# A change to a kernel

A Trainium2 kernel in Tile. Each change is traced through the code before it is run; then its result is given, and at the end why.

## The inputs

From the reference program:

~~~python
D_MODEL = 1024
BATCH = 1
SEQ = 512
DEPTH = 2
CHUNK = 64
N_BRANCH = 4
BRANCH_WIDTH = D_MODEL // N_BRANCH
RET_HEADS = 4
RET_DV = BRANCH_WIDTH // RET_HEADS
RET_DK = RET_DV // 2
ATT_HEADS = 4
ATT_DH = BRANCH_WIDTH // ATT_HEADS
ATT_LEFT_CHUNKS = 8
ATT_MAX_REL = 128
GLA_HEADS = 4
GLA_DV = BRANCH_WIDTH // GLA_HEADS
GLA_DK = GLA_DV // 2
GLA_GATE_RANK = 16
GLA_GATE_TAU = 16.0
S5_GROUP = 16
S5_GROUPS = BRANCH_WIDTH // S5_GROUP
S5_STATE = 64
D_FF = ((8 * D_MODEL // 3 + 255) // 256) * 256
DEEPNORM_ALPHA = (2.0 * DEPTH) ** 0.25
DEEPNORM_BETA = (8.0 * DEPTH) ** -0.25
LN_EPS = 1e-5
IN_SIZES = (
    RET_HEADS * RET_DK, RET_HEADS * RET_DK, RET_HEADS * RET_DV, RET_HEADS * RET_DV,
    ATT_HEADS * ATT_DH, ATT_HEADS * ATT_DH, ATT_HEADS * ATT_DH,
    GLA_HEADS * GLA_DK, GLA_HEADS * GLA_DK, GLA_HEADS * GLA_DV, GLA_HEADS * GLA_DV,
    GLA_GATE_RANK,
    BRANCH_WIDTH,
)
IN_WIDTH = sum(IN_SIZES)
~~~

The reference program's inputs, by name, type and shape:

~~~text
x: float32 [1, 512, 1024]
w_in: float32 [2, 1024, 2576]
gla_w_a: float32 [2, 16, 128]
gla_b_a: float32 [2, 128]
att_rel_bias: float32 [2, 4, 257]
s5_lambda_re: float32 [2, 16, 64]
s5_lambda_im: float32 [2, 16, 64]
s5_log_dt: float32 [2, 16]
s5_b_re: float32 [2, 16, 64, 16]
s5_b_im: float32 [2, 16, 64, 16]
s5_c_re: float32 [2, 16, 16, 64]
s5_c_im: float32 [2, 16, 16, 64]
s5_d: float32 [2, 256]
s5_w_glu: float32 [2, 256, 256]
s5_b_glu: float32 [2, 256]
w_gate: float32 [2, 4, 1024, 1024]
b_gate: float32 [2, 4, 1024]
w_branch: float32 [2, 4, 256, 1024]
w_out: float32 [2, 1024, 1024]
ln1_g: float32 [2, 1024]
ln1_b: float32 [2, 1024]
w_ffn_gate: float32 [2, 1024, 2816]
w_ffn_up: float32 [2, 1024, 2816]
w_ffn_down: float32 [2, 2816, 1024]
ln2_g: float32 [2, 1024]
ln2_b: float32 [2, 1024]
~~~

## The kernel

This version passes the check below. Parts that the changes do not touch are left out, as marked.

~~~python
import math
from contextlib import ExitStack
import numpy as np
import concourse.bass as bass
import concourse.tile as tile
from concourse import mybir
from concourse._compat import with_exitstack
F32 = mybir.dt.float32
F32R = mybir.dt.float32r
AF = mybir.ActivationFunctionType
ALU = mybir.AluOpType
AX = mybir.AxisListType
P = 128
S = 512
D = 1024
L = 2
NB = 4
CH = 64
NF = 22
DFF = NF * P
ALPHA = (2.0 * L) ** 0.25
EPS = 1e-5
TWO_PI = 2.0 * math.pi
MAGIC = 12582912.0
C_ID, C_PERM, C_M, C_MASK, C_IND, C_HALF = 0, 128, 256, 384, 640, 642
C_N = 644
S_BG, S_D, S_BGLU, S_LR, S_LI, S_LDT, S_FAR = 0, 32, 34, 36, 44, 52, 60
S_LN = 64
S_N = 96
BUFS = {"a": 53, "sg": 7, "acc": 8}
LAG = 1
CAP = 7
SPARE = 3.0
HOP = 0.15
LOAD = 5.0
class Pace:
    def __init__(self):
        self.at = {k: 0.0 for k in ("V", "G", "A", "T", "SP")}
        self.done = {}
        self.last = {}
        self.rings = {}
        self.ahead = False
    def cost(self, eng, name, out, ins):
        n = max(int(np.prod(x.shape[1:])) for x in [out, *ins])
        if eng == "T":
            n = int(np.prod(out.shape[1:]))
            return n * (0.4167e-3 if ins[0].dtype == F32R else 0.833e-3)
        if eng == "SP":
            return 0.05 + out.shape[0] * int(np.prod(out.shape[1:])) * 4 / 360e3
        if eng == "G":
            return 0.1 + n * (0.9e-3 if len(ins) == 0 else 2.1e-3)
        if eng == "A":
            return 0.06 + n * 0.88e-3
        psum = any(x.space == bass.MemoryType.PSUM for x in [out, *ins])
        return 0.068 + n * (0.52e-3 if name == "tensor_scalar" and not psum else 1.042e-3)
    def issue(self, eng, name, out, ins):
        c = self.cost(eng, name, out, ins)
        if self.ahead:
            self.at[eng] += c
            self.done[out.name] = self.at["T"], "T"
            return
        t = max([self.at[eng], self.last.get(("ring", out.name), 0.0)]
                + [self.when(x, eng) for x in ins])
        e = t + c
        self.at[eng] = t + 0.05 if eng == "SP" else e
        self.done[out.name] = e + (LOAD if eng == "SP" else 0.0), eng
        for x in [out, *ins]:
            self.last[x.name] = e
    def when(self, x, eng="T"):
        t, e = self.done.get(x.name, (0.0, eng))
        return t + (0.0 if e == eng else HOP)
    def ring(self, tag, bufs, x):
        r = self.rings.setdefault(tag, [])
        r.append(x.name)
        if len(r) > bufs:
            self.last["ring", x.name] = self.last.get(r[-1 - bufs], 0.0) + 0.15
    def ready(self, need):
        if callable(need):
            return need()
        return max([self.when(x) for x in need], default=0.0)
class Metered:
    def __init__(self, pace, key, eng):
        self.pace, self.key, self.eng = pace, key, eng
    def __getattr__(self, name):
        fn = getattr(self.eng, name)
        def call(out, *a, **kw):
            ins = [x for x in (*a, *kw.values()) if isinstance(x, bass.AP)]
            r = fn(out, *a, **kw)
            self.pace.issue(self.key, name, out, ins)
            return r
        return call
def bc(ap, shape):
    return ap.broadcast_to(shape)
@with_exitstack
def trunk_kernel(ctx: ExitStack, tc: tile.TileContext, xn, xt, wt, w2, wbr, wo, wgu, wdn,
                 cst, rot, dtab, par, nbias, wa, sb, sc, wglu, lng, lnb, out):
    nc = tc.nc
    pace = Pace()
    V, G, A, T, SP = (Metered(pace, *x) for x in (
        ("V", nc.vector), ("G", nc.gpsimd), ("A", nc.scalar), ("T", nc.tensor), ("SP", nc.sync)))
    def pool(name, bufs, **kw):
        return ctx.enter_context(tc.tile_pool(name=name, bufs=bufs, **kw))
    cp = pool("cp", 1)
    wp = pool("wp", 3)
    sm = pool("sm", 2)
    ap_ = pool("ap", 53)
    psm = pool("psm", 3, space=bass.MemoryType.PSUM)
    psx = pool("psx", 5, space=bass.MemoryType.PSUM)
    dr = pool("dr", 1, space=bass.MemoryType.DRAM)
    uid = [0]
    def nm(s):
        uid[0] += 1
        return f"{s}{uid[0]}"
    def slot(s, dt=F32, tag="a"):
        n = nm(s)
        return ap_.tile([P, 512], dt, tag=tag, name=n, bufs=BUFS[tag])
    def mm_ps(s):
        n = nm(s)
        x = psm.tile([P, 512], F32, tag="mm", name=n)
        pace.ring("mm", 3, x)
        return x
    def mx_ps(s):
        n = nm(s)
        x = psx.tile([P, 512], F32, tag="mx", name=n)
        pace.ring("mx", 5, x)
        return x
    def split(h, l, src):
        A.copy(h, src)
        V.tensor_tensor(l, src, h.bitcast(F32), ALU.subtract)
    def split_slots(s, src, tags=("a", "a")):
        h, l = slot(s + "h", F32R, tags[0]), slot(s + "l", F32R, tags[1])
        split(h, l, src)
        return h, l
    def three(pairs):
        (ah, al), (bh, bl) = pairs
        return ((ah, bh), (ah, bl), (al, bh))
    XH = cp.tile([P, 8, S], F32R, name="XH")
    XL = cp.tile([P, 8, S], F32R, name="XL")
    def load_x(k):
        r = slot("xr")
        SP.dma_start(r, xt[:, k, :])
        with tc.high_priority():
            split(XH[:, k, :], XL[:, k, :], r)
    ct = cp.tile([P, C_N], F32, name="ct")
    pt = cp.tile([P, L, S_N], F32, name="pt")
    ident = ct[:, C_ID:C_ID + P]
# ... lines 147 to 149 left out
    ind = ct[:, C_IND:C_IND + 2]
    mhalf = ct[:, C_HALF:C_HALF + 1]
    hb = cp.tile([P, L, 36], F32, name="hb")
    def s5_constants(l):
        NJ = 8
        def tt(o, a, b, op):
            V.tensor_tensor(o, a, b, op)
        def t8(s):
            return sm.tile([P, NJ], F32, tag=s, name=nm(s))
        mag, cfr, cfi = t8("mag"), t8("cfr"), t8("cfi")
        dt, ld, th = t8("dt"), t8("ld"), t8("th")
        lr, li = pt[:, l, S_LR:S_LR + 8], pt[:, l, S_LI:S_LI + 8]
        A.activation(dt, pt[:, l, S_LDT:S_LDT + 8], AF.Exp)
        tt(ld, lr, dt, ALU.mult)
        tt(th, li, dt, ALU.mult)
        A.activation(mag, ld, AF.Exp)
        n9 = 9 * NJ
        w = slot("s5w")
        thk, kf, kh, sn, t1, pr, pi = (w[:, n9 * i:n9 * i + n9] for i in range(7))
        for k in range(9):
            V.tensor_scalar(thk[:, NJ * k:NJ * k + NJ], th, float(2 ** k), None, ALU.mult)
# ... lines 171 to 174 left out
        V.tensor_scalar(kh, kh, -MAGIC * 4096.0, None, ALU.add)
        tt(kf, kf, kh, ALU.subtract)
        c1 = 6.28125
        c2 = float(np.float32(np.round((TWO_PI - c1) * 2 ** 21) / 2 ** 21))
        c3 = float(np.float32(TWO_PI - c1 - c2))
        for c in (c1, c2, c3):
            for kk in (kh, kf):
                V.scalar_tensor_tensor(thk, kk, -c, thk, ALU.mult, ALU.add)
        V.tensor_scalar(thk, thk, 3.1415925, -3.1415925, ALU.min, ALU.max)
        A.activation(pi, thk, AF.Sin)
        A.activation(sn, thk, AF.Sin, scale=0.5)
        tt(t1, sn, sn, ALU.mult)
        V.tensor_scalar(pr, t1, -2.0, 1.0, ALU.mult, ALU.add)
        nr, ni, den = t8("nr"), t8("ni"), t8("den")
        a1 = t1[:, 0:NJ]
# ... lines 190 to 207 left out
        for (er, ei, k0, lv) in ((*tabs[2:4], 0, 5), (*tabs[0:2], 5, 4)):
# ... lines 209 to 223 left out
    esp = dr.tile([8, 2, P, 512], F32, name="esp")
    def s5_table(j, tabs):
        v3 = lambda a: a.rearrange("p (a b) -> p a b", b=32)
        s3 = [P, 16, 32]
        er, ei, tm, tn = slot("er"), slot("ei"), slot("et"), slot("et")
        ar, ai = (bc(x[:, j, :].unsqueeze(2), s3) for x in tabs[0:2])
        br_, bi_ = (bc(x[:, j:j + 1, :], s3) for x in tabs[2:4])
        G.tensor_tensor(v3(er), ar, br_, ALU.mult)
        G.tensor_tensor(v3(tm), ai, bi_, ALU.mult)
        G.tensor_tensor(er, er, tm, ALU.subtract)
        G.tensor_tensor(v3(ei), ar, bi_, ALU.mult)
        G.tensor_tensor(v3(tn), ai, br_, ALU.mult)
        G.tensor_tensor(ei, ei, tn, ALU.add)
        return er, ei
    wdma = [None]
    def wload(src, n=1024, parts=1, between=None):
        r = wp.tile([P, 1024], F32, tag="wr", name=nm("wr"), bufs=2)
        pace.ahead = True
        h = wp.tile([P, 1024], F32R, tag="wh", name=nm("wh"))
        l = wp.tile([P, 1024], F32R, tag="wl", name=nm("wl"))
        for i in range(parts):
            c = slice(n // parts * i, n // parts * (i + 1))
            wdma[0] = SP.dma_start(r[:, c], src[:, c])
            with tc.high_priority():
                split(h[:, c], l[:, c], r[:, c])
            if between:
                between(i)
        pace.ahead = False
        return h, l
    def wload_s(src):
        hs, ls = [slot("wsh", F32R) for _ in range(2)], [slot("wsl", F32R) for _ in range(2)]
        r = wp.tile([P, 1024], F32, tag="wr", name=nm("wr"), bufs=2)
        pace.ahead = True
        SP.dma_start(r, src)
        with tc.high_priority():
            for i in range(2):
                split(hs[i], ls[i], r[:, 512 * i:512 * i + 512])
        pace.ahead = False
        return hs, ls
    def gemm_t(src, s, late=None):
        return gemm_ts([src], s, late)[0]
    def gemm_ts(srcs, s, late=None):
        wl = [wload(x) for x in srcs]
        pss = [mm_ps(s) for _ in srcs]
        for (t0, t1) in (((0, 256), (256, S)) if late else ((0, S),)):
            for i, ((h, l), ps) in enumerate(zip(wl, pss)):
                if late and t0 == 0 and i == len(wl) - 1:
                    late()
                n = 0
                for w, xx in ((h, XH), (h, XL), (l, XH)):
                    for k in range(8):
                        T.matmul(ps[:, t0:t1], w[:, P * k:P * k + P], xx[:, k, t0:t1],
                                 start=(n == 0), stop=(n == 23))
                        n += 1
        return pss
    def gemm_n(srcs, width, pre=None, late=None):
        pss = [mm_ps("gn") for _ in range(3)] + [mx_ps("gn")]
        ws = []
        def prod(c, t):
            h, l = ws[c]
            for kk in range(2):
                k = 2 * c + kk
                for j, (xx, w) in enumerate(((XH, h), (XL, h), (XH, l))):
                    T.matmul(pss[t][:, :width], xx[:, k, P * t:P * t + P],
                             w[:, kk * width:(kk + 1) * width],
                             start=(k == 0 and j == 0), stop=(k == 7 and j == 2))
        for c in range(4):
            ws.append(wload(srcs[c], 2 * width, 2, lambda i: pre(2 * c + i)) if pre else
                      wload(srcs[c], 2 * width))
            if late and c == 2:
                late()
            for t in range(3 if late and c < 3 else 4):
                prod(c, t)
            if late and c == 2:
                for c_ in range(3):
                    prod(c_, 3)
        return pss
    def layer_norm(l, w_, xh, pss, gt, bt, t, last):
        st = sm.tile([P, 2, 6], F32, tag="st", name=nm("st"))
        mv = sm.tile([P, 2], F32, tag="mv", name=nm("mv"))
        ve = sm.tile([P, 1], F32, tag="ve", name=nm("ve"))
        rs = sm.tile([P, 1], F32, tag="rs", name=nm("rs"))
        for h in range(2):
            V.scalar_tensor_tensor(xh[h], xh[h], ALPHA, pss[h], ALU.mult, ALU.add)
            V.bn_stats(st[:, h, :], xh[h])
        V.bn_aggr(mv, st)
        V.tensor_scalar(ve, mv[:, 1:2], EPS, None, ALU.add)
        power = G.tensor_tensor(rs, ve, mhalf, ALU.pow)
        if last and t == 3:
            for h in range(2):
                V.scalar_tensor_tensor(xh[h], xh[h], mv[:, 0:1], gt[h], ALU.subtract, ALU.mult)
            for h in range(2):
                V.scalar_tensor_tensor(xh[h], xh[h], rs, bt[h], ALU.mult, ALU.add)
                SP.dma_start(out[P * t:P * t + P, 512 * h:512 * h + 512], xh[h])
        elif last:
            nm_ = sm.tile([P, 1], F32, tag="nm", name=nm("nm"))
            V.scalar_tensor_tensor(nm_, mv[:, 0:1], -1.0, rs, ALU.mult, ALU.mult)
            for h, e in ((0, V), (1, G)):
                A.activation(xh[h], xh[h], AF.Identity, bias=nm_, scale=rs)
                e.tensor_tensor(xh[h], xh[h], gt[h], ALU.mult)
                e.tensor_tensor(xh[h], xh[h], bt[h], ALU.add)
                SP.dma_start(out[P * t:P * t + P, 512 * h:512 * h + 512], xh[h])
        else:
            for h in range(2):
                V.tensor_scalar(xh[h], xh[h], mv[:, 0:1], rs, ALU.subtract, ALU.mult)
        def rest():
            tp = [mx_ps("tp") for _ in range(2)]
            xf = [slot("xf") for _ in range(2)]
            for h in range(2):
                for k in range(4):
                    cols = slice(P * k, P * k + P)
                    T.transpose(tp[h][:, cols], xh[h][:, cols], ident)
            for h in range(2):
                for k in range(4):
                    cols = slice(P * k, P * k + P)
                    o = S_LN + 16 * w_ + 4 * h + k
                    g, b = pt[:, l, o:o + 1], pt[:, l, o + 8:o + 9]
                    if h and t == 3:
                        V.tensor_scalar(xf[h][:, cols], tp[h][:, cols], g, b, ALU.mult, ALU.add)
                    else:
                        A.activation(xf[h][:, cols], tp[h][:, cols], AF.Identity, bias=b, scale=g)
            for h in range(2):
                split(XH[:, 4 * h:4 * h + 4, P * t:P * t + P], XL[:, 4 * h:4 * h + 4, P * t:P * t + P],
                      xf[h].rearrange("p (k c) -> p k c", c=P))
        def rows():
            for h in range(2):
                G.tensor_tensor(xh[h], xh[h], gt[h], ALU.mult)
                G.tensor_tensor(xh[h], xh[h], bt[h], ALU.add)
        return rest, rows, power
    def proj_ln(l, w_, lh, ll, nk, wsrc, kl, ks, xh, gt, bt, last):
        pss = [[(mx_ps if 2 * t + h < 5 else mm_ps)("pj") for h in range(2)] for t in range(4)]
        ws = {}
        def prod(k, t, halves=(0, 1)):
            h_, l_ = ws[k]
            for j, (a, w) in enumerate(((lh[k], h_), (ll[k], h_), (lh[k], l_))):
                for h in halves:
                    T.matmul(pss[t][h], a[:, P * t:P * t + P], w[h],
                             start=(k == 0 and j == 0), stop=(k == nk - 1 and j == 2))
        def halved(x):
            return [x[:, 0:512], x[:, 512:1024]]
        for k in range(nk):
            ws[k] = (wload_s(wsrc[k]) if k >= nk - ks else
                     [halved(x) for x in wload(wsrc[k])])
            if k < nk - kl:
                for t in range(4):
                    prod(k, t)
        todo = []
        for t in range(4):
            for h in range(2):
                for k in range(nk - kl, nk):
                    prod(k, t, (h,))
            todo.append(layer_norm(l, w_, xh[t], pss[t], gt, bt, t, last))
            if t > 0 and not last:
                todo[t - 1][0]()
        def rows():
            with tc.issue_after(todo[3][2].ins):
                for x in todo:
                    x[1]()
        return todo[3][0], rows
    def ln_params(l, which):
        r = []
        for s, src in (("lg", lng), ("lb", lnb)):
            r.append([slot(s), slot(s)])
            for h in range(2):
                SP.dma_start(r[-1][h], bc(src[l, which][None, 512 * h:512 * h + 512], [P, 512]))
        return r
    def silu_of(ps):
        t, s = slot("st"), slot("sg")
        A.activation(t, ps, AF.Tanh, scale=0.5)
        V.scalar_tensor_tensor(s, t, 1.0, ps, ALU.add, ALU.mult)
        return s
    def head_norm(src, o):
        src3, o3, sh = (x.rearrange("p (a e) -> p a e", e=64) if x is not None else [P, 8, 64]
                        for x in (src, o, None))
        m = sm.tile([P, 8], F32, tag="hm", name=nm("hm"))
        v = sm.tile([P, 8], F32, tag="hv", name=nm("hv"))
        r = sm.tile([P, 8], F32, tag="hr", name=nm("hr"))
        q = slot("hq")
        V.tensor_reduce(m, src3, axis=AX.X, op=ALU.add)
        V.scalar_tensor_tensor(o3, bc(m.unsqueeze(2), sh), -1.0 / 64, src3, ALU.mult, ALU.add)
        A.activation(q, o, AF.Square)
        V.tensor_reduce(v, q.rearrange("p (a e) -> p a e", e=64), axis=AX.X, op=ALU.add)
        V.tensor_scalar(v, v, 1.0 / 64, EPS, ALU.mult, ALU.add)
        G.tensor_tensor(r, v, bc(mhalf, [P, 8]), ALU.pow)
        V.tensor_tensor(o3, o3, bc(r.unsqueeze(2), sh), ALU.mult)
    def attention(l, q, k, v, br):
        far = pt[:, l, S_FAR:S_FAR + 4]
        nbs, nbt, brs_, pr = [], [], [], {}
        for p in range(2):
            nb = slot("nb")
            nbt.append(nb)
            nbs.append(nb.rearrange("p (e c) -> p e c", e=2))
            SP.dma_start(nbs[p], nbias[l, :, 2 * p:2 * p + 2, :])
            brs_.append((slot("brh", F32R), slot("brl", F32R)))
        def scores(h, t):
            p, e = h // 2, h % 2
            rw = slice(64 * e, 64 * e + 64)
            w = P * (t + 1)
            ps = mx_ps("as")
            for j, (a, b) in enumerate(three((q[p], k[p]))):
                T.matmul(ps[:, :w], a[rw, P * t:P * t + P], b[rw, 0:w],
                         start=(j == 0), stop=(j == 2))
            x = slot("pp")
            lo = max(0, P * (t - 1))
            V.scalar_tensor_tensor(x[:, lo:w], ps[:, lo:w], 0.125,
                                   nbs[p][:, e, 256 - (w - lo):256], ALU.mult, ALU.add)
            if lo:
                A.activation(x[:, :lo], ps[:, :lo], AF.Identity, bias=far[:, h:h + 1], scale=0.125)
            m = sm.tile([P, 1], F32, tag="am", name=nm("am"), bufs=4)
            s = sm.tile([P, 1], F32, tag="as", name=nm("as"), bufs=4)
            V.tensor_reduce(m, x[:, :w], axis=AX.X, op=ALU.max, negate=True)
            A.activation(x[:, :w], x[:, :w], AF.Exp, bias=m, accum_out=s)
            V.reciprocal(s, s)
            V.tensor_scalar(x[:, :w], x[:, :w], s, None, ALU.mult)
            pr[h, t] = x
        def transposed(h, s_):
            w = S - P * s_
            ps = mx_ps("at")
            for t in range(s_, 4):
                T.transpose(ps[:, P * (t - s_):P * (t - s_) + P],
                            pr[h, t][:, P * s_:P * s_ + P], ident)
            h_, l_ = slot("pth", F32R), slot("ptl", F32R)
            split(h_[:, :w], l_[:, :w], ps[:, :w])
            return h_[:, :w], l_[:, :w]
        for t in range(4):
            yield [*q[0], *k[0], *nbt]
            scores(0, t)
        for h in range(4):
            p, e = h // 2, h % 2
            rw = slice(64 * e, 64 * e + 64)
            po, prev = mx_ps("ao"), None
            for s_ in range(5):
                cur = None
# ... lines 457 to 462 left out
                if prev:
                    yield prev
                    for j, (a, b) in enumerate(three((v[s_ - 1], prev))):
                        T.matmul(po[:, P * (s_ - 1):S], a[:, P * p:P * p + P], b,
                                 start=(s_ == 1 and j == 0), stop=(s_ == 4 and j == 2))
                prev = cur
            split(brs_[p][0][rw, :], brs_[p][1][rw, :], po[rw, :])
            if e:
                br[p] = brs_[p]
    def rotary(ps, ctab, stab, order):
        f = slot("rf")
        A.copy(f, ps)
        yield [f, ctab, stab]
        sw = mx_ps("rs")
        T.matmul(sw, perm, f, start=True, stop=True)
        a, b = slot("ra"), slot("rb")
        V.tensor_tensor(b, sw, stab, ALU.mult)
        V.tensor_tensor(a, f, ctab, ALU.mult)
        V.tensor_tensor(a, a, b, ALU.add)
        return spread(split_slots("rq", a), order)
    def spread(hl, order):
        x = dr.tile([3, P, 512], F32, name=nm("spr"))
        for i in range(3):
            SP.dma_start(x[i], hl[order[i]].bitcast(F32))
        return x
    def fetch(x, r0):
        r = slot("skr")
        SP.dma_start(r[0:96, :], x[:, r0:r0 + 32, :])
        return r
    def stack(r):
        y = slot("stk", F32R)
        A.copy(y[0:96, :], r[0:96, :])
        return y
    def retention(q, k, v, gate2, br):
        dt = slot("dt")
        SP.dma_start(dt, dtab)
        qs, ks, raw = {}, {}, {}
        def load(h):
            raw[h] = fetch(q, 32 * h), fetch(k, 32 * h)
        load(0)
        def scored(h, s_):
            if s_ == 0:
                yield [*raw[h], dt]
                qs[h], ks[h] = (stack(r) for r in raw.pop(h))
                if h < 3:
                    load(h + 1)
            yield [qs[h], ks[h]]
            scores(h, s_)
        def scores(h, s_):
            w = S - P * s_
            ps = mx_ps("rs")
            T.matmul(ps[:, :w], ks[h][0:96, P * s_:P * s_ + P], qs[h][0:96, P * s_:S],
                     start=True, stop=True)
            f = slot("rsf")
            V.tensor_tensor(f[:, 0:P], ps[:, 0:P], dt[:, P * h:P * h + P], ALU.mult)
            sh, sl = slot("rsh", F32R), slot("rsl", F32R)
            split(sh[:, 0:P], sl[:, 0:P], f[:, 0:P])
            if s_ < 3:
                split(sh[:, P:w], sl[:, P:w], ps[:, P:w])
            st[h, s_] = sh[:, :w], sl[:, :w]
        st, todo = {}, [(h, s_) for h in range(4) for s_ in range(4)]
        for _ in range(2):
# ... lines 525 to 551 left out
    def gla_in(pss):
        gk, gv = slot("gk"), []
        ga = sm.tile([P, 4, 32], F32, tag="ga", name=nm("ga"))
        G.memset(ga[:, :, 16:32], 1.0)
        for t in range(4):
            A.copy(gk[:, P * t:P * t + P], pss[t][:, 0:P])
            A.copy(ga[:, t, 0:16], pss[t][:, 384:400])
            g = slot("gv", F32R)
            split(g[:, 0:256], g[:, 256:512], pss[t][:, 128:384])
            gv.append(g)
        return gk, ga, gv
    def gla(l, gk, ga, gv, qf, gate2, br):
# ... lines 564 to 566 left out
        ps = mx_ps("ga")
# ... lines 568 to 586 left out
        A.activation(e, e, AF.Exp, scale=-1.0)
        A.activation(e, e, AF.Ln, bias=1.0)
        V.scalar_tensor_tensor(la, z, 0.0, e, ALU.min, ALU.subtract)
        yield [la]
        ps = mx_ps("gs")
        T.matmul(ps, mlat, la, start=True, stop=True)
        A.activation(e, ps, AF.Exp)
        V.tensor_tensor(e, e, gk, ALU.mult)
        ps = mx_ps("gl")
        for t in range(4):
            T.matmul(ps[:, 2 * t:2 * t + 2], la[:, P * t:P * t + P], ind, start=True, stop=True)
        gc = sm.tile([P, 8], F32, tag="gc", name=nm("gc"))
        A.activation(gc, ps[:, 0:8], AF.Exp)
        kdh = split_slots("kd", e)
        o, po, prev, sts = [], None, None, {}
# ... lines 602 to 635 left out
        for p in range(2):
# ... lines 637 to 642 left out
            br[p] = split_slots("br", f)
    def s5(l, s5c, uspr, br):
        bst = {}
        def load_b(c):
            r = bst[c] = slot("sbr")
            SP.dma_start(r[0:96, :], sb[l, :, 512 * c:512 * c + 512])
        def split_b(c):
            r, b = bst[c], slot("sbs", F32R)
            A.copy(b[0:96, :], r[0:96, :])
            V.tensor_tensor(b[64:96, :], r[64:96, :], b[64:96, :].bitcast(F32), ALU.subtract)
            bst[c] = b
# ... lines 654 to 667 left out
        yg, tabs, xs, py, ust, us = [], {}, {}, {}, {}, {}
        def load(j):
            if j % 2 == 0:
                load_b(j // 2)
            ust[j] = fetch(uspr[j // 4], 32 * (j % 4))
            if l == 0:
                tabs[j] = s5_table(j, small)
            else:
                tabs[j] = (slot("er"), slot("ei"))
                for x in range(2):
                    SP.dma_start(tabs[j][x], esp[j, x])
        def prepare(j):
            if j % 2 == 0:
                split_b(j // 2)
            ust[j] = stack(ust[j])
# ... lines 683 to 705 left out
        def states(j, cp4, m1, m2, m3, m4):
            er, ei = tabs.pop(j)
            mg = bc(mag[:, j:j + 1], [P, 512])
            V.tensor_tensor_scan(m2, mg, m1, 0.0, ALU.mult, ALU.add)
            V.tensor_tensor_scan(m4, mg, m3, 0.0, ALU.mult, ALU.add)
            V.tensor_tensor(m1, er, m2, ALU.mult)
            V.tensor_tensor(m3, ei, m4, ALU.mult)
            V.tensor_tensor(m1, m1, m3, ALU.subtract)
            V.tensor_tensor(m3, er, m4, ALU.mult)
            V.tensor_tensor(er, ei, m2, ALU.mult)
            V.tensor_tensor(m3, m3, er, ALU.add)
            xs[j] = cp4, split_slots("xr", m1), split_slots("xi", m3)
# ... lines 718 to 761 left out
            ps = mx_ps("sg")
# ... lines 763 to 774 left out
    def spare(*need):
        return lambda: max(pace.at["V"] - SPARE, pace.ready(need))
    def gate_stream(l, order, brs, mix):
        sgs, bws, acc = {}, {}, [None] * 8
        def gate(bi, i):
            pg = gemm_t(wt[l, 13 + 8 * bi + i], "pg")
            sgs[bi, i] = slot("sg", tag="sg")
            A.activation(sgs[bi, i], pg, AF.Tanh, bias=hb[:, l, 8 * bi + i:8 * bi + i + 1], scale=0.5)
        def load(bi, c):
            bws[bi, c] = slot("bwr")
            SP.dma_start(bws[bi, c], wbr[l, bi, c])
        def branch(bi, i, first, last):
            sg = sgs.pop((bi, i))
            pb = mm_ps("pb")
            n = 0
            for k in range(2):
                for a, b in three((bws[bi, i // 2], brs[bi][k])):
                    c0 = 256 * (i % 2) + P * k
                    T.matmul(pb, a[:, c0:c0 + P], b, start=(n == 0), stop=(n == 5))
                    n += 1
            if first:
                acc[i] = slot("acc", tag="acc")
                V.scalar_tensor_tensor(acc[i], sg, 1.0, pb, ALU.add, ALU.mult)
            else:
                V.scalar_tensor_tensor(sg, sg, 1.0, pb, ALU.add, ALU.mult)
                (V if last else G).tensor_tensor(acc[i], acc[i], sg, ALU.add)
            if last:
                h, l_ = slot("mh", F32R), slot("ml", F32R)
                A.activation(h, acc[i], AF.Copy, scale=0.5)
                V.scalar_tensor_tensor(l_, acc[i], 0.5, h.bitcast(F32), ALU.mult, ALU.subtract)
                mix.append((h, l_))
        todo = [(bi, i) for bi in order for i in range(8)]
        ng = nb = nl = ns = 0
        def inputs_at():
            x = brs[todo[nb][0]]
            return None if x[0] is None or x[1] is None else pace.ready([*x[0], *x[1]])
        def can():
            return 0.0 if ng < len(todo) and ng - nb < CAP else inputs_at()
        while nb < len(todo):
            yield can
            at = inputs_at()
            more = ng < len(todo) and ng - nb < CAP
            if ng - nb >= 2 and at is not None and at <= pace.at["T"] or not more:
                branch(*todo[nb], nb < 8, nb >= 24)
                nb += 1
            else:
                gate(*todo[ng])
                ng += 1
            while ns < min(nl, (nb + 6) // 2):
                c = todo[2 * ns][0], todo[2 * ns][1] // 2
                if pace.when(bws[c]) > pace.at["T"] and ns > nb // 2:
                    break
                bws[c] = split_slots("bw", bws[c])
                ns += 1
            while nl < min(len(todo), nb + 6) // 2:
                load(todo[2 * nl][0], todo[2 * nl][1] // 2)
                nl += 1
    def run(fill, *gens):
        live = [[g, next(g)] for g in (*gens, fill)]
        while live:
            at = [pace.ready(x[1]) for x in live]
            ok = [i for i, t in enumerate(at) if t is not None]
            now = [i for i in ok if at[i] <= pace.at["T"]]
            i = now[0] if now else min(ok, key=lambda j: at[j])
            try:
                live[i][1] = next(live[i][0])
            except StopIteration:
                live.pop(i)
    def chain(*gens):
        for g in gens:
            yield from g
    xsp = dr.tile([S, D], F32, name="xsp")
    rest = None
    for l in range(L):
        tt_ = lambda i, s: gemm_t(wt[l, i], s)
        pv = gemm_n(w2[l, 0], 512, load_x if l == 0 else None, rest)
        vr, va = [], []
        for t in range(4):
            for c, v in enumerate((vr, va)):
                x = slot("v", F32R)
                split(x[:, 0:256], x[:, 256:512], pv[t][:, 256 * c:256 * c + 256])
                v.append((x[:, 0:256], x[:, 256:512]))
        uspr = []
        for i in range(2):
            ps = tt_(11 + i, "su")
            uspr.append(spread(split_slots("u", ps), (0, 1, 0)))
        if l == 0:
            SP.dma_start(ct, cst)
            SP.dma_start(pt, par)
            G.tensor_scalar(hb, pt[:, :, 0:36], 0.5, None, ALU.mult)
            s5c = s5_constants(0)
        aq = [split_slots("aq", tt_(4 + i, "aq")) for i in range(2)]
        ak = [split_slots("ak", tt_(6 + i, "ak")) for i in range(2)]
        if l > 0:
            rows()
            with tc.issue_after(wdma[0].ins):
                for t in range(4):
                    for h in range(2):
                        SP.dma_start(xsp[P * t:P * t + P, 512 * h:512 * h + 512], xh[t][h])
        brs = [[None, None] for _ in range(4)]
        mix = []
        rd = {}
        def ret():
            tabs = []
            for i in range(4):
                tabs.append(slot("rot"))
                SP.dma_start(tabs[i], rot[i])
            yield ()
            q = yield from rotary(tt_(0, "rq"), *tabs[0:2], (0, 1, 0))
            yield ()
            k = yield from rotary(tt_(1, "rk"), *tabs[2:4], (0, 0, 1))
            g = []
            for i in range(2):
                yield ()
                g.append(silu_of(tt_(2 + i, "rg")))
            yield lambda: None if brs[1][0] is None else 0.0
            yield from retention(q, k, vr, g, brs[0])
        def gl():
            yield lambda: None if brs[1][1] is None else 0.0
            kv = gla_in(gemm_n(w2[l, 1], 400))
            yield ()
            gq = slot("gq")
            A.activation(gq, tt_(8, "gq"), AF.Copy, scale=32.0 ** -0.5)
            g = []
            for i in range(2):
                yield ()
                g.append(silu_of(tt_(9 + i, "gr")))
            yield lambda: None if brs[0][0] is None else 0.0
            yield from gla(l, *kv, gq, g, brs[2])
        g_gate = gate_stream(l, (1, 0, 2, 3), brs, mix)
        run(g_gate, attention(l, aq, ak, va, brs[1]), ret(), gl(), s5(l, s5c, uspr, brs[3]))
        xh = [[slot("x") for _ in range(2)] for _ in range(4)]
        for t in range(4):
            for h in range(2):
                src = xn if l == 0 else xsp
                SP.dma_start(xh[t][h], src[P * t:P * t + P, 512 * h:512 * h + 512])
        gt, bt = ln_params(l, 0)
        rest, rows = proj_ln(l, 0, [m[0] for m in mix], [m[1] for m in mix], 8, wo[l], 4, 2, xh, gt, bt, False)
        gt, bt = ln_params(l, 1)
        ghs, gls = [], []
        ps = gemm_ts([wgu[l, i] for i in range(3)], "pg", rest)
        for f in range(NF):
            if f > 0:
                ps += [gemm_t(wgu[l, i], "pg") for i in range(max(3, 2 * f), 2 * f + 2)]
            pg, pu = ps[2 * f:2 * f + 2]
            if f == 1:
                rows()
            s = slot("fs")
            A.activation(s, pg, AF.Silu)
            V.tensor_tensor(s, s, pu, ALU.mult)
            h, l_ = split_slots("g", s, ("acc", "acc") if f < 4 else ("sg", "sg") if f < 7 else ("a", "a"))
            ghs.append(h)
            gls.append(l_)
            if l + 1 < L and f == 0:
                s5c = s5_constants(l + 1)
            if l + 1 < L and f % 2 == 0 and 4 <= f < 20:
                j = f // 2 - 2
                for i, x in enumerate(s5_table(j, s5c[3])):
                    SP.dma_start(esp[j, i], x)
        rest, rows = proj_ln(l, 1, ghs, gls, NF, wdn[l], 4, 2, xh, gt, bt, l == L - 1)
def _tiles(w):
    *b, k, n = w.shape
    w = w.reshape(*b, k // P, P, n // P, P)
    nb = len(b)
    w = np.moveaxis(w, nb + 2, nb)
    w = np.swapaxes(w, nb + 1, nb + 2)
    return np.ascontiguousarray(w.reshape(*b, n // P, P, k))
def _constants():
    f = np.float32
    c = np.zeros((P, C_N), f)
    i = np.arange(P)
    c[:, C_ID:C_ID + P] = np.eye(P, dtype=f)
# ... lines 947 to 959 left out
    cos = np.tile(np.concatenate([cos, cos]), (4, 1)).astype(np.float64)
    sin = np.tile(np.concatenate([-sin, sin]), (4, 1)).astype(np.float64)
# ... lines 962 to 967 left out
def _layout(inp):
# ... lines 969 to 971 left out
    cut = np.cumsum([0, 128, 128, 256, 256, 256, 256, 256, 128, 128, 256, 256, 16, 256])
    rq, rk, rv, rg, aq, ak, av, gq, gk, gv, gr, ga, su = (
        w[:, :, cut[i]:cut[i + 1]] for i in range(13))
    r = {}
    x = a["x"].reshape(S, D)
    r["xn"] = np.ascontiguousarray(x)
    r["xt"] = np.ascontiguousarray(x.T.reshape(8, P, S).transpose(1, 0, 2))
    t_in = _tiles(np.concatenate([rq, rk, rg, aq, ak, gq, gr, su], axis=2))
    gates = _tiles(a["w_gate"]).reshape(L, NB * 8, P, D)
    r["wt"] = np.concatenate([t_in, gates], axis=1)
    two = []
    for cols in ((rv, av), (gk, gv, ga)):
        c = np.concatenate(cols, axis=2)
        n = c.shape[2]
        two.append(np.ascontiguousarray(
            c.reshape(L, 4, 2, P, n).transpose(0, 1, 3, 2, 4).reshape(L, 4, P, 2 * n)))
    r["w2a"], r["w2b"] = two
# ... lines 989 to 992 left out
    r["wgu"] = np.stack([_tiles(a["w_ffn_gate"]), _tiles(a["w_ffn_up"])], axis=2).reshape(L, 2 * NF, P, D)
# ... lines 994 to 1032 left out
def _emit(tc, t):
    a = dict(t)
    l2 = [[t["w2a"][l], t["w2b"][l]] for l in range(L)]
    class _W2:
        def __getitem__(self, i):
            return l2[i[0]][i[1]]
    a.pop("w2a")
    a.pop("w2b")
    trunk_kernel(tc, w2=_W2(), **a)
def kernel(**inputs):
# ... lines 1043 to 1046 left out
    for name, v in _layout(inputs).items():
        arrays["in_" + name] = v
        args[name] = nc.dram_tensor("in_" + name, v.shape, mybir.dt.from_np(v.dtype),
                                    kind="ExternalInput").ap()
    args["out"] = nc.dram_tensor("out_0_dram", (S, D), F32, kind="ExternalOutput").ap()
# ... lines 1052 to 1056 left out
~~~

## The check

Each version is built for the chip and then run in the instruction-level simulator with its race detector on. The run must end, and the outputs must be finite and agree with the reference within bounds. A version can fail by a data race, a semaphore race, a deadlock, NaN or inf, wrong values, a read of memory that it has not written, or a refusal by the build. The simulator fills memory that was never written with NaN and refuses most reads of bytes that still belong to an earlier tile. Tile gives a tile its slot at its first write; tiles of one tag take their slots in the order in which the code first writes them, while other ready work may be reordered; a deadlock over slots is found when the kernel is built.

## Change 1, to the kernel above

~~~diff
--- before.py
+++ after.py
@@ -27,7 +27,12 @@
 S_BG, S_D, S_BGLU, S_LR, S_LI, S_LDT, S_FAR = 0, 32, 34, 36, 44, 52, 60
 S_LN = 64
 S_N = 96
-BUFS = {"a": 53, "sg": 7, "acc": 8}
+MIXERS = {"a": 37, "sg": 7, "acc": 8}
+HELD = {"g": 22}
+FFN = {"wu": 2, "ws": 5, "wk": 15, "po": 6}
+DOWN = {"a": 30}
+WIDE = {"wu": 1024}
+PAIRS = 6
 LAG = 1
 CAP = 7
 SPARE = 3.0
@@ -103,7 +108,8 @@
     cp = pool("cp", 1)
     wp = pool("wp", 3)
     sm = pool("sm", 2)
-    ap_ = pool("ap", 53)
+    bp = pool("bp", PAIRS)
+    lp = pool("lp", 1)
     psm = pool("psm", 3, space=bass.MemoryType.PSUM)
     psx = pool("psx", 5, space=bass.MemoryType.PSUM)
     dr = pool("dr", 1, space=bass.MemoryType.DRAM)
@@ -111,9 +117,21 @@
     def nm(s):
         uid[0] += 1
         return f"{s}{uid[0]}"
+    phases = []
+    def phase(name, tags):
+        st = ExitStack()
+        phases.append((st, st.enter_context(tc.tile_pool(
+            name=nm(name), bufs=1, reuse_waits="tile")), tags))
+    def close():
+        phases.pop()[0].close()
     def slot(s, dt=F32, tag="a"):
+        p, tags = next(x[1:] for x in phases if tag in x[2])
+        return p.tile([P, WIDE.get(tag, 512)], dt, tag=tag, name=nm(s), bufs=tags[tag])
+    def kept(s):
+        return lp.tile([P, 512], F32, tag=s, name=nm(s))
+    def pair(s):
         n = nm(s)
-        return ap_.tile([P, 512], dt, tag=tag, name=n, bufs=BUFS[tag])
+        return bp.tile([P, 1024], F32R, tag="b", name=n, bufs=PAIRS)
     def mm_ps(s):
         n = nm(s)
         x = psm.tile([P, 512], F32, tag="mm", name=n)
@@ -131,6 +149,10 @@
         h, l = slot(s + "h", F32R, tags[0]), slot(s + "l", F32R, tags[1])
         split(h, l, src)
         return h, l
+    def split_pair(s, src):
+        x = pair(s)
+        split(x[:, 0:512], x[:, 512:1024], src)
+        return x[:, 0:512], x[:, 512:1024]
     def three(pairs):
         (ah, al), (bh, bl) = pairs
         return ((ah, bh), (ah, bl), (al, bh))
@@ -298,7 +320,7 @@
                 for c_ in range(3):
                     prod(c_, 3)
         return pss
-    def layer_norm(l, w_, xh, pss, gt, bt, t, last):
+    def layer_norm(l, w_, xh, pss, gt, bt, t, last, sums):
         st = sm.tile([P, 2, 6], F32, tag="st", name=nm("st"))
         mv = sm.tile([P, 2], F32, tag="mv", name=nm("mv"))
         ve = sm.tile([P, 1], F32, tag="ve", name=nm("ve"))
@@ -308,7 +330,7 @@
             V.bn_stats(st[:, h, :], xh[h])
         V.bn_aggr(mv, st)
         V.tensor_scalar(ve, mv[:, 1:2], EPS, None, ALU.add)
-        power = G.tensor_tensor(rs, ve, mhalf, ALU.pow)
+        G.tensor_tensor(rs, ve, mhalf, ALU.pow)
         if last and t == 3:
             for h in range(2):
                 V.scalar_tensor_tensor(xh[h], xh[h], mv[:, 0:1], gt[h], ALU.subtract, ALU.mult)
@@ -327,8 +349,11 @@
             for h in range(2):
                 V.tensor_scalar(xh[h], xh[h], mv[:, 0:1], rs, ALU.subtract, ALU.mult)
         def rest():
+            for h in range(2):
+                SP.dma_start(xsp[P * t:P * t + P, 512 * h:512 * h + 512], xh[h])
             tp = [mx_ps("tp") for _ in range(2)]
-            xf = [slot("xf") for _ in range(2)]
+            xf = [kept(f"xf{h}") if sums is not None and t == 1 else
+                  slot("xf", tag="g" if sums is not None and t == 3 else "a") for h in range(2)]
             for h in range(2):
                 for k in range(4):
                     cols = slice(P * k, P * k + P)
@@ -343,27 +368,54 @@
                     else:
                         A.activation(xf[h][:, cols], tp[h][:, cols], AF.Identity, bias=b, scale=g)
             for h in range(2):
-                split(XH[:, 4 * h:4 * h + 4, P * t:P * t + P], XL[:, 4 * h:4 * h + 4, P * t:P * t + P],
-                      xf[h].rearrange("p (k c) -> p k c", c=P))
-        def rows():
+                if sums is None or t < 2 or h == 1:
+                    split(XH[:, 4 * h:4 * h + 4, P * t:P * t + P],
+                          XL[:, 4 * h:4 * h + 4, P * t:P * t + P],
+                          xf[h].rearrange("p (k c) -> p k c", c=P))
+            if sums is not None:
+                block_sums(sums, t, xf)
+        return rest
+    def block_sums(sums, t, xf):
+        raw, parts = sums
+        raw.append(xf)
+        if t < 2:
+            return
+        e = G if t == 2 else V
+        (b11, b21), (b12, b22) = raw[t - 2], xf
+        t1, t2, t3, t4 = (slot("bs", tag="a" if t == 2 else "g") for _ in range(4))
+        cols = slice(P * (t - 2), P * (t - 2) + P)
+        for i, (o, a, b) in enumerate(((t1, b12, b11), (t2, b22, t1), (t3, b22, b12), (t4, b21, t2))):
+            e.tensor_tensor(o, a, b, ALU.subtract)
+            h, l_ = (x[:, :, cols] for x in parts[i])
+            split(h, l_, o.rearrange("p (k c) -> p k c", c=P))
+    def residual(l, which, src, scaled):
+        xh = [[kept(f"x{h}") if t == 3 else slot("x") for h in range(2)] for t in range(4)]
+        gb = None if scaled else ln_params(l, which)
+        for t in range(4):
             for h in range(2):
-                G.tensor_tensor(xh[h], xh[h], gt[h], ALU.mult)
-                G.tensor_tensor(xh[h], xh[h], bt[h], ALU.add)
-        return rest, rows, power
-    def proj_ln(l, w_, lh, ll, nk, wsrc, kl, ks, xh, gt, bt, last):
+                SP.dma_start(xh[t][h], src[P * t:P * t + P, 512 * h:512 * h + 512])
+                if gb:
+                    G.tensor_tensor(xh[t][h], xh[t][h], gb[0][h], ALU.mult)
+                    G.tensor_tensor(xh[t][h], xh[t][h], gb[1][h], ALU.add)
+        return xh
+    def proj_ln(l, w_, a, nk, wsrc, kl, ks, xh, gt, bt, last, sums=None, also=None):
         pss = [[(mx_ps if 2 * t + h < 5 else mm_ps)("pj") for h in range(2)] for t in range(4)]
         ws = {}
         def prod(k, t, halves=(0, 1)):
             h_, l_ = ws[k]
-            for j, (a, w) in enumerate(((lh[k], h_), (ll[k], h_), (lh[k], l_))):
+            for j, (x, w) in enumerate(((a[k][0], h_), (a[k][1], h_), (a[k][0], l_))):
                 for h in halves:
-                    T.matmul(pss[t][h], a[:, P * t:P * t + P], w[h],
+                    T.matmul(pss[t][h], x[:, P * t:P * t + P], w[h],
                              start=(k == 0 and j == 0), stop=(k == nk - 1 and j == 2))
         def halved(x):
             return [x[:, 0:512], x[:, 512:1024]]
         for k in range(nk):
             ws[k] = (wload_s(wsrc[k]) if k >= nk - ks else
                      [halved(x) for x in wload(wsrc[k])])
+            if not isinstance(a[k], tuple):
+                a[k] = split_slots("ap", a[k])
+            if also:
+                also(k)
             if k < nk - kl:
                 for t in range(4):
                     prod(k, t)
@@ -372,14 +424,10 @@
             for h in range(2):
                 for k in range(nk - kl, nk):
                     prod(k, t, (h,))
-            todo.append(layer_norm(l, w_, xh[t], pss[t], gt, bt, t, last))
+            todo.append(layer_norm(l, w_, xh[t], pss[t], gt, bt, t, last, sums))
             if t > 0 and not last:
-                todo[t - 1][0]()
-        def rows():
-            with tc.issue_after(todo[3][2].ins):
-                for x in todo:
-                    x[1]()
-        return todo[3][0], rows
+                todo[t - 1]()
+        return todo[3]
     def ln_params(l, which):
         r = []
         for s, src in (("lg", lng), ("lb", lnb)):
@@ -414,7 +462,8 @@
             nbt.append(nb)
             nbs.append(nb.rearrange("p (e c) -> p e c", e=2))
             SP.dma_start(nbs[p], nbias[l, :, 2 * p:2 * p + 2, :])
-            brs_.append((slot("brh", F32R), slot("brl", F32R)))
+            x = pair("br")
+            brs_.append((x[:, 0:512], x[:, 512:1024]))
         def scores(h, t):
             p, e = h // 2, h % 2
             rw = slice(64 * e, 64 * e + 64)
@@ -844,8 +893,91 @@
         for g in gens:
             yield from g
     xsp = dr.tile([S, D], F32, name="xsp")
+    PRE = 3
+    def ffn(l, parts, rest):
+        X = lambda k0, c0: [[x[:, k0 + k, c0:c0 + 256] for k in range(4)] for x in (XH, XL)]
+        b11, b21, b22 = X(0, 0), X(4, 0), X(4, 256)
+        t1, t2, t3, t4 = ([[x[:, k, :] for k in range(4)] for x in p] for p in parts)
+        def weights(f):
+            rg, ru = wp.tile([P, 1024], F32, tag="wr", name=nm("wr"), bufs=2), slot("wu", tag="wu")
+            h, l_ = (wp.tile([P, 1024], F32R, tag=t, name=nm(t)) for t in ("wh", "wl"))
+            SP.dma_start(rg, wgu[l, 2 * f])
+            SP.dma_start(ru, wgu[l, 2 * f + 1])
+            split(h, l_, rg)
+            a11, a12, a21, a22 = rg[:, 0:512], rg[:, 512:1024], ru[:, 0:512], ru[:, 512:1024]
+            w = {1: (h[:, 0:512], l_[:, 0:512]), 2: (h[:, 512:1024], l_[:, 512:1024])}
+            s1, s2, s3, s4 = (slot("ws", tag="ws") for _ in range(4))
+            G.tensor_tensor(s1, a21, a22, ALU.add)
+            G.tensor_tensor(s2, s1, a11, ALU.subtract)
+            G.tensor_tensor(s3, a11, a21, ALU.subtract)
+            G.tensor_tensor(s4, a12, s2, ALU.subtract)
+            for n, x in ((6, s2), (5, s1), (7, s3), (3, s4), (4, a22)):
+                w[n] = split_slots("wk", x, ("wk", "wk"))
+            return w
+        def product(ps, w, x, first):
+            n = 0
+            for a, b in three((w, x)):
+                for k in range(4):
+                    T.matmul(ps, a[:, P * k:P * k + P], b[k], start=first and n == 0,
+                             stop=n == 11, skip_group_check=True)
+                    n += 1
+        def head(w):
+            pa = mx_ps("fa")[:, 0:256]
+            u = slot("fu", tag="po")
+            product(pa, w[1], b11, True)
+            A.copy(u[:, 0:256], pa)
+            return pa, u
+        def head2(w, pa):
+            product(pa, w[2], b21, False)
+            s = slot("fs", tag="po")
+            A.activation(s[:, 0:256], pa, AF.Silu)
+            return s
+        def tile_of(w, pa, u, s):
+            pb, pc = mx_ps("fb")[:, 0:256], mm_ps("fc")[:, 0:256]
+            v, y = slot("fv", tag="po"), slot("fy", tag="po")
+            p1, u2, p15 = u[:, 0:256], u[:, 256:512], v[:, 0:256]
+            product(pb, w[6], t2, True)
+            V.tensor_tensor(u2, pb, p1, ALU.add)
+            product(pc, w[5], t1, True)
+            V.tensor_tensor(p15, pc, p1, ALU.add)
+            if s is None:
+                s = head2(w, pa)
+            product(pb, w[7], t3, False)
+            V.tensor_tensor(y[:, 256:512], pb, p15, ALU.add)
+            product(pc, w[3], b22, False)
+            V.tensor_tensor(s[:, 256:512], pc, u2, ALU.add)
+            A.activation(s[:, 256:512], s[:, 256:512], AF.Silu)
+            product(pb, w[4], t4, False)
+            V.tensor_tensor(y[:, 0:256], pb, p1, ALU.add)
+            return s, y
+        ws, hs, ss, gs = {}, {}, {}, []
+        for f in range(PRE):
+            ws[f] = weights(f)
+            hs[f] = head(ws[f])
+            if f == 0:
+                rest()
+            if f:
+                ss[f - 1] = head2(ws[f - 1], hs[f - 1][0])
+        ss[PRE - 1] = head2(ws[PRE - 1], hs[PRE - 1][0])
+        for f in range(NF):
+            if f >= PRE:
+                ws[f] = weights(f)
+                hs[f] = head(ws[f])
+            s, y = tile_of(ws.pop(f), *hs.pop(f), ss.pop(f, None))
+            g = slot("g", tag="g")
+            V.tensor_tensor(g, s, y, ALU.mult)
+            gs.append(g)
+        return gs
+    s5c_ = [None]
+    def tables(k):
+        if k == 0:
+            s5c_[0] = s5_constants(1)
+        elif k % 2 == 0 and k <= 16:
+            for i, x in enumerate(s5_table(k // 2 - 1, s5c_[0][3])):
+                SP.dma_start(esp[k // 2 - 1, i], x)
     rest = None
     for l in range(L):
+        phase("mx", MIXERS)
         tt_ = lambda i, s: gemm_t(wt[l, i], s)
         pv = gemm_n(w2[l, 0], 512, load_x if l == 0 else None, rest)
         vr, va = [], []
@@ -862,15 +994,9 @@
             SP.dma_start(ct, cst)
             SP.dma_start(pt, par)
             G.tensor_scalar(hb, pt[:, :, 0:36], 0.5, None, ALU.mult)
-            s5c = s5_constants(0)
-        aq = [split_slots("aq", tt_(4 + i, "aq")) for i in range(2)]
-        ak = [split_slots("ak", tt_(6 + i, "ak")) for i in range(2)]
-        if l > 0:
-            rows()
-            with tc.issue_after(wdma[0].ins):
-                for t in range(4):
-                    for h in range(2):
-                        SP.dma_start(xsp[P * t:P * t + P, 512 * h:512 * h + 512], xh[t][h])
+            s5c_[0] = s5_constants(0)
+        aq = [split_pair("aq", tt_(4 + i, "aq")) for i in range(2)]
+        ak = [split_pair("ak", tt_(6 + i, "ak")) for i in range(2)]
         brs = [[None, None] for _ in range(4)]
         mix = []
         rd = {}
@@ -902,36 +1028,24 @@
             yield lambda: None if brs[0][0] is None else 0.0
             yield from gla(l, *kv, gq, g, brs[2])
         g_gate = gate_stream(l, (1, 0, 2, 3), brs, mix)
-        run(g_gate, attention(l, aq, ak, va, brs[1]), ret(), gl(), s5(l, s5c, uspr, brs[3]))
-        xh = [[slot("x") for _ in range(2)] for _ in range(4)]
-        for t in range(4):
-            for h in range(2):
-                src = xn if l == 0 else xsp
-                SP.dma_start(xh[t][h], src[P * t:P * t + P, 512 * h:512 * h + 512])
-        gt, bt = ln_params(l, 0)
-        rest, rows = proj_ln(l, 0, [m[0] for m in mix], [m[1] for m in mix], 8, wo[l], 4, 2, xh, gt, bt, False)
-        gt, bt = ln_params(l, 1)
-        ghs, gls = [], []
-        ps = gemm_ts([wgu[l, i] for i in range(3)], "pg", rest)
-        for f in range(NF):
-            if f > 0:
-                ps += [gemm_t(wgu[l, i], "pg") for i in range(max(3, 2 * f), 2 * f + 2)]
-            pg, pu = ps[2 * f:2 * f + 2]
-            if f == 1:
-                rows()
-            s = slot("fs")
-            A.activation(s, pg, AF.Silu)
-            V.tensor_tensor(s, s, pu, ALU.mult)
-            h, l_ = split_slots("g", s, ("acc", "acc") if f < 4 else ("sg", "sg") if f < 7 else ("a", "a"))
-            ghs.append(h)
-            gls.append(l_)
-            if l + 1 < L and f == 0:
-                s5c = s5_constants(l + 1)
-            if l + 1 < L and f % 2 == 0 and 4 <= f < 20:
-                j = f // 2 - 2
-                for i, x in enumerate(s5_table(j, s5c[3])):
-                    SP.dma_start(esp[j, i], x)
-        rest, rows = proj_ln(l, 1, ghs, gls, NF, wdn[l], 4, 2, xh, gt, bt, l == L - 1)
+        run(g_gate, attention(l, aq, ak, va, brs[1]), ret(), gl(), s5(l, s5c_[0], uspr, brs[3]))
+        xh = residual(l - 1, 1, xn if l == 0 else xsp, l == 0)
+        parts = [[x[:, 0:4, 256:512] for x in (XH, XL)]]
+        for _ in range(3):
+            parts.append([pair(x).rearrange("p (k c) -> p k c", c=256) for x in ("bh", "bl")])
+        rest = proj_ln(l, 0, mix, 8, wo[l], 4, 2, xh, None, None, False, ([], parts))
+        close()
+        phase("hd", HELD)
+        phase("ff", FFN)
+        gs = ffn(l, parts, rest)
+        close()
+        phase("dn", DOWN)
+        xh = residual(l, 0, xsp, False)
+        gt, bt = ln_params(l, 1) if l == L - 1 else (None, None)
+        rest = proj_ln(l, 1, gs, NF, wdn[l], 4, 2, xh, gt, bt, l == L - 1,
+                       also=tables if l + 1 < L else None)
+        close()
+        close()
 def _tiles(w):
     *b, k, n = w.shape
     w = w.reshape(*b, k // P, P, n // P, P)
~~~

### Trace

1. The diff, in order.
- Constants: `BUFS` gives way to `MIXERS` (a 37, sg 7, acc 8), `HELD` (g 22), `FFN` (wu 2, ws 5, wk 15, po 6), `DOWN` (a 30), `WIDE`, `PAIRS = 6`.
- Pools: `ap` goes; `bp`, `lp` and phase pools arrive; `slot` looks up its tag in the open phases; `kept`, `pair` and `split_pair` are new.
- `layer_norm`: the row affine is dropped; `rest` stores xh to `xsp`, picks homes for xf and calls `block_sums`.
- `residual` reloads rows and applies gamma and beta. `proj_ln` takes pairs or raw tiles, and an `also` hook.
- attention: br moves to `pair`.
- `ffn`: seven block products per f, with `PRE = 3`. `tables` carries the S5 tables.
- Main loop: phases mx, hd, ff, dn; aq and ak become pairs.

2. Does SBUF space grow? Mixer phase: 37+7+8 = 52 slots of 2 KiB = 104 KiB, plus bp 6·4 = 24 and lp 4·2 = 8, total 136 KiB. Before: 53+7+8 = 68 slots = 136 KiB. FFN phase: g 44 + wu 8 + ws 10 + wk 30 + po 12 = 104 KiB. Down phase: 44+60 = 104 KiB. The peak is unchanged.

3. Do the phase lookups resolve? `slot` takes the first open phase whose tags hold the tag. While hd and ff are open, `rest` for t=3 asks for "g" (hd) and never for "a": xf and the sums both choose "g". Layer 1's `gemm_n(..., rest)` runs after `phase("mx")` opens, so "a" exists there. `tables` runs with dn open, where "a" exists. All tags are found.

4. Does data outlive its pool? `rest` for t=3 runs after mx closes. It reads xh[3], from `kept("x0"/"x1")`, and raw[1], from `kept("xf0"/"xf1")`; both lie in `lp`. raw[0] is read at t=2, inside mx. The new users of the closed pool's bytes depend on release waits from Tile. Nothing printed leaves a late reader in mx.

5. Pairs: aq 2, ak 2, br 2 take six slots, first written in that order. The six parts tiles follow, once attention and the gates have read the earlier ones. They are first written in the t2, t3, t4 order of `block_sums`, h before l. Layer 1's aq waits for the layer 0 ffn reads, which come earlier in the code. No cycle arises.

6. Does the algebra hold? P1=a11·b11, P2=a12·b21, P5=s1·t1, P6=s2·t2, P7=s3·t3, P3=s4·b22, P4=a22·(b21−t2).
- Gate left: P1+P2.
- Gate right: `pc`=P5+P3, plus u2=P6+P1.
- Up right: `pb`=P6+P7, plus p15=P5+P1.
- Up left: `pb`=P6+P7+P4, plus P1.

Expanding each gives the right block, for instance P1+P6+P5+P3 = a11·b12+a12·b22. t1 lives in XH/XL[:,0:4,256:512], which is why `rest` skips h=0 for t≥2. `residual(-1, ...)` with l=0 has `scaled` True, so it loads no parameters.

7. PSUM: `product(..., False)` adds onto a bank whose first product used start=True. The Trainium skill's PSUM page says a later matmul without first_mm accumulates where the bit is set, and permits a synchronised read of a partial sum. Each of pa, pb and pc has its own tile, so no other group clears its bits. Each V add has one PSUM input. G touches only SBUF.

8. Slots of "g": 2 xf, then 4 sums, then 22 results. The first six are released after `block_sums`, so g16 to g21 can take them. The live maximum is 22.

9. "wk": each `weights` makes 10 tiles over 15 slots. With PRE=3 the prefetch asks for 30. f=0 holds 10 and f=1 gets five; the sixth waits for a release in `tile_of(0)`. head(1) and head(2) use only wh and wl (3 slots each). wr for f=2 needs wr0, whose readers (split, s2, s3, s4) need no further wk slot. Thus blocked wk copies can be passed by other ready work; this tag closes provided `tile_of(0)` can run.

10. Can `tile_of(0)` run? Tag "po" has 6 slots. `head` makes `u = slot("fu", tag="po")`; `head2` makes `s = slot("fs", tag="po")`; `tile_of` makes `v, y`. First writes by hand:
- f=0: u0, by `A.copy(u[:, 0:256], pa)`. Slot 1.
- f=1: u1, then head2(0) writes s0. Slots 2, 3.
- f=2: u2, then head2(1) writes s1. Slots 4, 5.
- after the loop: `ss[PRE - 1] = head2(...)` writes s2. Slot 6.
- tile_of(0): `V.tensor_tensor(p15, pc, p1, ALU.add)` is v0's first write, the seventh tile.

11. Could one of the six be free before v0? u0's last reader is `V.tensor_tensor(y[:, 0:256], pb, p1, ALU.add)`. That write goes to y0, an eighth po tile, first written after v0. s0 is last read by `V.tensor_tensor(g, s, y, ALU.mult)`, which needs y0, and y0[:,256:512] reads p15 in v0. u1 and u2 are last read in tile_of(1) and tile_of(2), s1 and s2 by the multiplies that follow these; their v1 and v2 come behind v0 in the tag's order. Every holder's release lies behind v0.

12. Can reordering rescue it? Only if v0 and y0 took slots before s1 or s2. Tiles of one tag are first written in code order, and s1 and s2 stand before `tile_of(0)`. The u2 write in tile_of(0) targets u0's own right half and frees nothing. A prefetch of 3 holds 2·3 = 6 tiles and tile_of needs two more: 8 against 6. `reuse_waits="tile"` concerns a mode not printed, while the count stays `bufs=tags[tag]` = 6.

13. Remaining places, briefly.
- dn: six xh, up to eight parameter tiles, eight ap tiles held for the last four k and eight wload_s tiles come to 30. Older ap tiles release in order.
- wu and ws free after their splits.
- `xsp` is stored in `rest` before each `residual` load in code, and Tile tracks the dependency.
- `_layout` and `s5_constants` are left out in part; no verdict rests on them.

14. Weighing: the algebra, space, PSUM flags and pool lifetimes close. The po cycle appears in layer 0's ffn on every schedule, since v0 waits for u0 and u0 is released only after y0, which follows v0. The forecast is a deadlock over slots, found when the kernel is built.

Verdict before the run: it deadlocks (chance of passing: 5 in 100).

### Result

The version deadlocked.

~~~text
DeadlockException: Deadlock detected!
Tile fv1034_4578 (needed by I-4605, InstTensorTensor from kernel.py::93) is waiting for a slot of tag 'po' of pool 'ff960' (bufs=6); all of that tag's slots are held by fs1009_4495, fs1030_4560, fs1031_4574, fu1008_4469, fu1029_4534, fu980_4378.
Tile wu1100_5067 (needed by I-5071, InstDMACopy from kernel.py::93) is waiting for a slot of tag 'wu' of pool 'ff960' (bufs=2); all of that tag's slots are held by wu1048_4793, wu1074_4930.
Tile wr1125_5203 (needed by I-5207, InstDMACopy from kernel.py::93) is waiting for a slot of tag 'wr' of pool 'wp' (bufs=2); all of that tag's slots are held by wr1073_4929, wr1099_5066.
Tile fc1068_4844 (needed by I-4860, InstMatmult from kernel.py::93) is waiting for a slot of tag 'mm' of pool 'psm' (bufs=3); all of that tag's slots are held by fc1033_4577, fc1038_4649, fc1043_4721.
Tile fa1091_4965 (needed by I-4967, InstMatmult from kernel.py::93) is waiting for a slot of tag 'mx' of pool 'psx' (bufs=5); all of that tag's slots are held by fa1065_4828, fb1032_4576, fb1037_4648, fb1042_4720, fb1067_4843.
Tile wkl1060_4817 (needed by I-4819, InstTensorTensor from kernel.py::93) is waiting for a slot of tag 'wk' of pool 'ff960' (bufs=15); all of that tag's slots are held by wkh1003_4460, wkh1005_4464, wkh1024_4525, wkh1026_4529, wkh1057_4812, wkh1059_4816, wkh975_4369, wkh977_4373, wkl1004_4461, wkl1006_4465, wkl1025_4526, wkl1027_4530, wkl1058_4813, wkl976_4370, wkl978_4374.
Tile ws1080_4940 (needed by I-4944, InstTensorTensor from kernel.py::93) is waiting for a slot of tag 'ws' of pool 'ff960' (bufs=5); all of that tag's slots are held by ws1053_4802, ws1054_4803, ws1077_4937, ws1078_4938, ws1079_4939.
If the tiles on a line above must be live at the same time, raise bufs= for their tag or give some of them another tag.
  line 1166, in kernel: with tile.TileContext(nc) as tc:
~~~

## Trying a fix

Steps 10 to 12 found it: `fv1034` is v0, and the six 'po' holders are fu980, fu1008, fu1029, fs1009, fs1030, fs1031. A repair must supply eight slots; two come from "wk", where one tile of f needs ten, so `PRE = 3` and the space total stay.

~~~diff
--- before.py
+++ after.py
@@ -30,5 +30,5 @@
 MIXERS = {"a": 37, "sg": 7, "acc": 8}
 HELD = {"g": 22}
-FFN = {"wu": 2, "ws": 5, "wk": 15, "po": 6}
+FFN = {"wu": 2, "ws": 5, "wk": 13, "po": 8}
 DOWN = {"a": 30}
 WIDE = {"wu": 1024}
~~~

With eight "po" slots, v0 and y0 join the six prefetched tiles, and the multiply into g0 then releases u0, s0, v0 and y0. The FFN phase still takes 104 KiB. With 13 "wk" slots f=0 gets its ten and f=1 three; the rest follow as products 6, 5, 7, 3 and 4 release theirs, while head(1) and head(2) need no "wk" tile. The chief risk is a later fault in the down phase or layer 1, which this deadlock hid. Chance of passing: 71 in 100.

The patched version passed the check.

The run confirms that eight "po" slots cure the fault and that 13 "wk" slots suffice; the patched version was not run on a chip. It gives up two slots of "wk" room for weights split ahead. "A repair must supply eight slots" is too strong: with `PRE = 2`, untried, the count is six. The multiply into g0 releases s0 and y0; u0 and v0 are last read earlier, by the adds into `y`.

## Why change 1 failed

The rule is the one stated with the check: tiles of one tag are first written in the order of the code, so a tile whose release needs a later first write of the same tag cannot make room for it. Before the change no tile of `fs` outlived its trip: `slot("fs")` drew on the 53 slots of "a", and the trip that wrote it also read it last, in its split.

On a chip. The build stops while the instructions are being ordered, so no program exists and nothing reaches a chip.

The trace in hindsight. The forecast was right, and by the true cause. Steps 10 to 12 decided it and hold. Step 9's condition, that the "wk" wait closes if `tile_of(0)` can run, fits the message: for each of f=0, 1 and 2 only the last four "wk" tiles are still held, and f=3 has three, 15 in all, so earlier ones had been released. The patched version settles that "wk" suffices even at 13. Step 4 leans on release waits that are not printed, and step 12 sets aside `reuse_waits="tile"`; the finding depends on neither.

To carry over. Wherever the release of a tile needs a later first write of its own tag, count the tiles held when that write comes, with the one it writes, and compare the sum with `bufs`. When a kernel prefetches several trips of a loop, these are the tiles those trips hold plus those the first consuming trip first writes before it releases any.
